# A change to a kernel

A Trainium2 kernel in Tile for eight cores. Each change is traced through the code before it is run; then its result is given, and at the end why.

## The inputs

From the reference program:

~~~python
D_MODEL = 1024
BATCH = 1
SEQ = 1024
DEPTH = 2
N_MEM = 256
A_HEADS = 4
A_QK_DIM = 64
A_V_DIM = 2 * A_QK_DIM
A_QK_COLS = A_HEADS * 2 * A_QK_DIM
A_WIDTH = A_HEADS * A_V_DIM
POOL_WINDOWS = (2, 4, 8, 16)
POOL_GROUPS = len(POOL_WINDOWS)
POOL_GROUP_DIM = (D_MODEL // 2) // POOL_GROUPS
POOL_WIDTH = POOL_GROUPS * POOL_GROUP_DIM
EVEN_IN = 2 * A_QK_COLS + A_WIDTH + POOL_WIDTH
EVEN_MIX = A_WIDTH + POOL_WIDTH
CONV_WIDTH = 3
CONV_DIM = D_MODEL
X_HEADS = 4
X_HEAD_DIM = D_MODEL // X_HEADS
D_FF = 4 * D_MODEL
REL_BUCKETS = 32
REL_MAX_EXACT = REL_BUCKETS // 2
REL_MAX_DIST = 128
Q_BLOCK = 128
N_EVEN = (DEPTH + 1) // 2
N_ODD = DEPTH // 2
EPS = 1e-6
kernel_name = "hybrid_diffattn_pool_shortconv_trunk"
_drawn_inputs = setup_float32
def setup_float32(seed: int = 0) -> dict:
    key = jax.random.key(0)
    ks = iter(jax.random.split(key, 32))
    f32 = jnp.float32
    def nrm(shape, scale):
        return jax.random.normal(next(ks), shape, f32) * scale
    def gain(shape):
        return 1.0 + nrm(shape, 0.02)
    return {
        "x": nrm((BATCH, SEQ, D_MODEL), 1.0),
        "mem": nrm((BATCH, N_MEM, D_MODEL), 1.0),
        "rel_bias": nrm((REL_BUCKETS, A_HEADS), 0.5),
        "mem_norm_g": gain((D_MODEL,)),
        "norm_mix_g": gain((DEPTH, D_MODEL)),
        "norm_xattn_g": gain((DEPTH, D_MODEL)),
        "norm_mlp_g": gain((DEPTH, D_MODEL)),
        "final_norm_g": gain((D_MODEL,)),
        "ab_w_in": nrm((N_EVEN, D_MODEL, EVEN_IN), D_MODEL ** -0.5),
        "ab_w_out": nrm((N_EVEN, EVEN_MIX, D_MODEL), EVEN_MIX ** -0.5),
        "lambda_q1": nrm((N_EVEN, A_QK_DIM), 0.1),
        "lambda_k1": nrm((N_EVEN, A_QK_DIM), 0.1),
        "lambda_q2": nrm((N_EVEN, A_QK_DIM), 0.1),
        "lambda_k2": nrm((N_EVEN, A_QK_DIM), 0.1),
        "subln_g": gain((N_EVEN, A_V_DIM)),
        "pool_w": nrm((N_EVEN, POOL_GROUPS, POOL_GROUP_DIM, POOL_GROUP_DIM), POOL_GROUP_DIM ** -0.5),
        "pool_scale": 1.0 + nrm((N_EVEN, POOL_WIDTH), 0.1),
        "conv_w_in": nrm((N_ODD, D_MODEL, 3 * CONV_DIM), D_MODEL ** -0.5),
        "conv_w": nrm((N_ODD, CONV_WIDTH, CONV_DIM), CONV_WIDTH ** -0.5),
        "conv_w_out": nrm((N_ODD, CONV_DIM, D_MODEL), CONV_DIM ** -0.5),
        "xattn_wq": nrm((DEPTH, D_MODEL, D_MODEL), D_MODEL ** -0.5),
        "xattn_wkv": nrm((DEPTH, D_MODEL, 2 * D_MODEL), D_MODEL ** -0.5),
        "xattn_wo": nrm((DEPTH, D_MODEL, D_MODEL), D_MODEL ** -0.5),
        "mlp_w1": nrm((DEPTH, D_MODEL, D_FF), D_MODEL ** -0.5),
        "mlp_w2": nrm((DEPTH, D_FF, D_MODEL), D_FF ** -0.5),
    }
def setup_float32(seed=0):
    import zlib
    import numpy as np
    out = dict(_drawn_inputs(seed))
    spreads = {}
    factors = {'mem_norm_g': 8.0,
     'norm_xattn_g': 8.0,
     'final_norm_g': 8.275,
     'lambda_q1': 8.0,
     'subln_g': 4.846,
     'norm_mlp_g': 2.817}
    for name, (base, spread) in spreads.items():
        noise = np.random.default_rng([zlib.crc32(name.encode()), seed]).standard_normal(out[name].shape)
        drawn = base * np.exp(spread * noise) if base else spread * noise
        out[name] = __import__('jax').numpy.asarray(drawn.astype(out[name].dtype))
    for name, factor in factors.items():
        out[name] = (out[name] * factor).astype(out[name].dtype)
    return out
def setup_inputs():
    return {k: jnp.asarray(v).astype(jnp.bfloat16) for k, v in setup_float32(0).items()}
~~~

## The kernel

This version passes the check below. Parts that the changes do not touch are left out, as marked.

~~~python
import math
import ml_dtypes
import numpy as np
import concourse.bass as bass
from concourse import mybir
from concourse.replica_groups import get_cc_xor_peer_info
BF = mybir.dt.bfloat16
FP = mybir.dt.float16
F32 = mybir.dt.float32
FR = mybir.dt.float32r
ACT = mybir.ActivationFunctionType
ALU = mybir.AluOpType
AX = mybir.AxisListType
G8 = [list(range(8))]
EPS = 1e-6
NEG = -1.0e30
def input_shard_spec():
    return {
        "mlp_w1": (None, None, "hbm"),
        "mlp_w2": (None, "hbm", None),
        "conv_w": (None, None, "hbm"),
        "conv_w_out": (None, "hbm", None),
        "mem": (None, "hbm", None),
        "xattn_wq": (None, None, ("core_a", "core_b")),
        "xattn_wo": (None, ("core_a", "core_b"), None),
    }
def _bucket(n):
    if n < 16:
        return n
    v = np.float32(np.log(np.float32(n) / np.float32(16))) / np.float32(math.log(8.0)) * np.float32(16)
    return min(16 + int(v), 31)
def _bias_table():
    e = np.zeros((33, 384), np.float32)
    for i in range(384):
        d = 255 - i
        if d < 0:
            e[32, i] = 1.0
        else:
            e[_bucket(d), i] += 8.0
            e[31, i] -= 8.0
    return e.astype(ml_dtypes.bfloat16)
def _bands():
    b = np.zeros((4, 128, 3, 128), np.float32)
    for g, w in enumerate((2, 4, 8, 16)):
        for t in range(128):
            for s in range(max(0, t - w + 1), t + 1):
                b[g, s, 0, t] = 1.0 / w
                b[g, s, 2, t] = 1.0 / min(t + 1, w)
            for s in range(t - w + 1, 0):
                b[g, s + 128, 1, t] = 1.0 / w
            b[g, t, 0, t] -= 1.0
            b[g, t, 2, t] -= 1.0
    return b.reshape(4, 128, 384).astype(np.float16)
def kernel(tc, ins, outs):
# ... lines 55 to 57 left out
    with ExitStack() as ctx:
        cp = ctx.enter_context(tc.tile_pool(name="const", bufs=1))
        ring = ctx.enter_context(tc.tile_pool(name="ring", bufs=6))
        wk = ctx.enter_context(tc.tile_pool(name="work", bufs=2))
        big = ctx.enter_context(tc.tile_pool(name="big", bufs=1))
        psB = ctx.enter_context(tc.tile_pool(name="psB", bufs=2, space=bass.MemoryType.PSUM))
        psT = ctx.enter_context(tc.tile_pool(name="psT", bufs=2, space=bass.MemoryType.PSUM))
        psA_ = tc.tile_pool(name="psA", bufs=2, space=bass.MemoryType.PSUM)
        psA = psA_.__enter__()
        dp = ctx.enter_context(tc.tile_pool(name="dr", bufs=1, space=bass.MemoryType.DRAM))
        SP, POOL = mybir.EngineType.SP, mybir.EngineType.Pool
        ctx.enter_context(tc.manual_schedule(engines={SP, POOL}))
        def after(inst, dep):
            tc.add_manual_dep(
                inst.ins,
                dep.ins.name,
                mybir.DependencyInfo(mybir.DependencyClass.Sync, mybir.DependencyReason.DATA),
                reason="DMA queue order",
            )
        def to_pair(cc, sem, dst, src):
            for arm in tc.SwitchCoreId([POOL]):
                p = get_cc_xor_peer_info(arm.logical, 1, node_id_4=arm.node_id_4)
                q = get_cc_xor_peer_info(arm.logical ^ 1, 1, node_id_4=arm.node_id_4)
                cc.remote_dma(dst, src, remote_sem=sem, pid=p.peer_pid, routing_id=p.peer_routing_id, dma_engine_mask=p.peer_dma_mask)
                cc.wait_inc(sem, bin(q.peer_dma_mask).count("1"), acquire=[dst])
        def to_first(cc, dst, src):
            for arm in tc.SwitchCoreId([POOL]):
                rank = arm.logical % 8
                first = arm.logical - rank
                if rank:
                    p = get_cc_xor_peer_info(arm.logical, rank, node_id_4=arm.node_id_4)
                    cc.remote_dma(dst[:, rank, :], src, remote_sem=cc.sems[rank // 4], pid=p.peer_pid, routing_id=p.peer_routing_id, dma_engine_mask=p.peer_dma_mask)
                else:
                    cc.wait_entry_barrier(synchronizes=[dst[:, 1:8, :]])
                    for z, ranks in enumerate((range(1, 4), range(4, 8))):
                        masks = [get_cc_xor_peer_info(first + r, r, node_id_4=arm.node_id_4).peer_dma_mask for r in ranks]
                        cc.wait_inc(cc.sems[z], sum(bin(m).count("1") for m in masks), acquire=[dst[:, ranks.start : ranks.stop, :]])
        def pa():
            return psA.tile([128, 1024], F32, tag="A", name="pA")
        def pair():
            return [psC.tile([128, 512], F32, tag="C", name="pC") for _ in range(2)]
        def pb():
            return psB.tile([128, 512], F32, tag="B", name="pB")
        def pt(dt=FP):
            return psT.tile([128, 1024], dt, tag="T", name="pT")
# ... lines 103 to 105 left out
        wz = cp.tile([128, 512], BF, name="wz")
        nc.vector.memset(wz[:], 0.0)
        def warm(ps, n):
            for _ in range(n):
                nc.tensor.matmul(ps[:, 0:512], lhsT=wz[:, 0:128], rhs=wz[:], start=True, stop=True)
        rows1 = cp.tile([16, 128], BF, name="rows1")
        rows2 = cp.tile([128, 128], BF, name="rows2")
        nc.vector.memset(rows2[:], 0.0)
        ident = cp.tile([128, 128], BF, name="ident_s")
        nc.sync.dma_start(out=ident[:], in_=ident_d[:, :])
        nc.sync.dma_start(out=rows1[0:16, :], in_=ins["norm_mix_g"].rearrange("l (k p) -> (l k) p", p=128))
        xs4 = big.tile([128, 4, 1024], BF, tag="sr", name="xs4")
        xts = [wk.tile([128, 1024], BF, tag="xt", name=f"xt{t}", bufs=4)[:] for t in range(4)] + [xs4[:, t, :] for t in range(4)]
        def xload(t):
            nc.sync.dma_start(out=xts[t], in_=ins["x"][0, t * 128 : (t + 1) * 128, :])
# ... lines 121 to 124 left out
        relc = cp.tile([32, 1], BF, name="relc")
        nc.gpsimd.dma_start(out=relc[:], in_=ins["rel_bias"][:, bass.ds(head, 1)])
        ebias = cp.tile([33, 384], BF, name="ebias_s")
# ... lines 128 to 139 left out
        band = cp.tile([128, 384], FP, name="band")
        nc.gpsimd.dma_start(out=band[:], in_=band_d[bass.ds(head, 1), :, :].rearrange("o p n -> (o p) n"))
        poolw = cp.tile([64, 128], BF, name="poolw")
        nc.gpsimd.dma_start(out=poolw[:], in_=ins["pool_w"][0].rearrange("g c d -> (g c) d")[bass.ds(pid * 64, 64), :])
        w_in = ins["ab_w_in"][0].rearrange("(k p) n -> p k n", p=128)
        LO = slice(64, 320)
        wr = big.tile([128, 8, 320], BF, tag="t3", name="wr")
        whi = big.tile([128, 8, 320], FP, tag="t6", name="whi")
        wlo = big.tile([128, 8, 256], BF, tag="e4a", name="wlo")
# ... lines 149 to 159 left out
            def part(i):
                if i == 0:
                    nc.sync.dma_start(out=wq3, in_=ins["xattn_wq"][l].rearrange("(k p) n -> p k n", p=128))
                elif i == 1:
                    nc.sync.dma_start(out=wk3[:, :, 0:256], in_=wkv[:, :, bass.ds(head * 256, 256)])
                elif i == 2:
                    nc.sync.dma_start(out=wk3[:, :, 256:512], in_=wkv[:, :, bass.ds(head * 256 + 1024, 256)])
                else:
                    nc.sync.dma_start(out=wo3, in_=ins["xattn_wo"][l].rearrange("(k p) n -> p k n", p=128))
            return part, wq3, wk3, wo3
        identh = cp.tile([128, 128], FP, name="identh")
        nc.vector.tensor_copy(identh[:], ident[:])
        identr = cp.tile([128, 128], FR, name="identr")
        nc.vector.tensor_copy(identr[:], ident[:])
        identf = cp.tile([128, 128], F32, name="identf")
        nc.vector.tensor_copy(identf[:], ident[:])
        onesf = cp.tile([128, 128], F32, name="onesf")
        nc.vector.memset(onesf[:], 1.0)
        epst = cp.tile([128, 1], F32, name="epst")
        nc.vector.memset(epst[:], EPS)
        nc.scalar.preload_act_table_set("natural_log_exp_and_others")
        def rsqrt(dst, src):
            nc.scalar.activation(dst, src, ACT.Ln, bias=epst[:])
            nc.scalar.activation(dst, dst, ACT.Exp, scale=-0.5)
        gT1 = cp.tile([128, 16], F32, name="gT1")
        gT = cp.tile([128, 128], F32, name="gT")
        def gcol(r, n=8):
            src = gT1 if r < 16 else gT
            return src[:, r : r + n].unsqueeze(2).to_broadcast([128, n, 128])
        def table_g_t(wqT, wq3, d):
            ps = pt(BF)
            for k in range(8):
                nc.tensor.transpose(ps[:, k * 128 : (k + 1) * 128], wq3[:, k, d * 128 : (d + 1) * 128], ident[:])
            nc.vector.tensor_copy(wqT[:, d, :], ps[:])
        def table_g_a(l, wq3):
            wqT = wk.tile([128, 2, 1024], FP, tag="wqT", name="wqT", bufs=1)
            for d in range(2):
                table_g_t(wqT, wq3, d)
            return [wqT]
        def table_g_k(l, wk3, g):
# ... lines 200 to 207 left out
            kT_ = wk.tile([128, 2, 2, 128], FP, tag="kvT", name="kT_")
# ... lines 209 to 213 left out
        def table_g_b(l, g):
            wqT, kT_ = g
            gg = wk.tile([128, 1024], FP if l else FR, tag="xt" if l else "gg", name="gg", bufs=4 if l else 1)
            nz = 2 if l == 0 else 1
            for c in range(2):
                gps = pb()
                for k in range(4):
                    for d in range(2):
                        for z in range(nz):
                            nc.tensor.matmul(
                                gps[:, k * 128 : (k + 1) * 128],
                                lhsT=wqT[:, d, (4 * c + k) * 128 : (4 * c + k + 1) * 128],
                                rhs=kT_[:, z, d, :],
                                start=(d == 0 and z == 0),
                                stop=(d == 1 and z == nz - 1),
                            )
                nc.vector.tensor_tensor(
                    out=gg[:, c * 512 : (c + 1) * 512].rearrange("p (k t) -> p k t", k=4),
                    in0=gps[:].rearrange("p (k t) -> p k t", k=4),
                    in1=gcol(16 + 8 * l + 4 * c, 4),
                    op=ALU.mult,
                )
            return gg
        def table_v(l, wk3, vps=None):
            vps = vps or pb()
            for d in range(2):
                for k in range(8):
                    nc.tensor.matmul(vps[:, d * 128 : (d + 1) * 128], lhsT=wk3[:, k, 256 + d * 128 : 384 + d * 128], rhs=memT[:, k, :], start=(k == 0), stop=(k == 7))
            vT_ = wk.tile([128, 2, 2, 128], FP, tag="kvT", name="vT_")[:, 0]
            nc.scalar.copy(vT_, vps[:, 0:256].rearrange("p (d t) -> p d t", d=2))
            return vT_
        def table_u(l, vT_, wo3):
            gu = wk.tile([128, 1024], FP, tag="gu", name="gu")
            for c in range(2):
                ups = pb()
                for d in range(2):
                    nc.tensor.matmul(ups[:], lhsT=vT_[:, d, :], rhs=wo3[:, d, c * 512 : (c + 1) * 512], start=(d == 0), stop=(d == 1))
                nc.scalar.copy(gu[:, c * 512 : (c + 1) * 512], ups[:])
            return gu
        h = big.tile([128, 1024], F32, name="h")
        def small(name):
            return wk.tile([128, 1], F32, tag=name, name=name, bufs=2)[:]
        def scaled(name, a, mul):
            t = small(name)
            nc.vector.tensor_scalar(out=t, in0=a, scalar1=mul, scalar2=None, op0=ALU.mult)
            return t
        def prescale(q, src=None):
            hs = wk.tile([128, 1024], F32, tag="msr", name="hs", bufs=1)
            nc.vector.tensor_scalar(out=hs[:], in0=h[:] if src is None else src, scalar1=q, scalar2=None, op0=ALU.mult)
            return hs
        def gather(dst, src, stream, dep=None):
            with tc.collective(replica_groups=G8, shared_outs=[dst], sems=1, stream=stream) as cc:
                if dep is not None:
                    after(nc.gpsimd.nop(), dep)
                inc = cc.remote_dma_broadcast_einops(dst, src[:], remote_sem=cc.sems[0], repeat="R p f -> S p R f")
                sent = nc.gpsimd.nop()
                cc.wait_inc(cc.sems[0], inc, acquire=[dst])
            return sent
        qkT = big.tile([128, 2, 1024], FR, tag="qr", name="qkT")
        qT = qkT[0:64, 0, :]
        kT = qkT[0:64, 1, :]
        vaug = big.tile([128, 8, 130], FP, tag="e4b", name="vaug")
        uu = big.tile([128, 8, 64], FP, name="uu")
        nc.vector.tensor_copy(vaug[:, :, 128:130], onesf[:, 0:16].rearrange("p (a b) -> p a b", b=2))
        memT = big.tile([128, 8, 128], FP, name="memT")
        meml = wk.tile([128, 8, 128], FP, tag="hTp", name="meml", bufs=1)
        PE, ACTE, DVE = mybir.EngineType.PE, mybir.EngineType.Activation, mybir.EngineType.DVE
        ctx.enter_context(tc.manual_schedule(engines={PE, ACTE, DVE}))
        xTs, r2s = {}, {}
        def xpose(c):
            xT = xTs[c] = ring.tile([128, 8, 256], BF, tag="w", name="xT")
            for s in range(2):
                ps = pt(BF)
                for k in range(8):
                    nc.tensor.transpose(ps[:, k * 128 : (k + 1) * 128], xts[2 * c + s][:, k * 128 : (k + 1) * 128], ident[:])
                nc.vector.tensor_copy(xT[:, :, s * 128 : (s + 1) * 128], ps[:].rearrange("p (k t) -> p k t", k=8))
        def square(src, acc):
            junk = wk.tile([128, 1024], BF, tag="junk", name="junk", bufs=1)
            return nc.scalar.activation(junk[:], src, ACT.Square, scale=1.0 / 32, accum_out=acc)
        def stats(c):
            ss2 = wk.tile([128, 2], F32, tag="ss2", name="ss2")
            square(xts[2 * c], ss2[:, 0:1])
            sq = square(xts[2 * c + 1], ss2[:, 1:2])
            r2s[c] = wk.tile([128, 2], F32, tag="r2", name="r2", bufs=4)
            rsqrt(r2s[c][:], ss2[:])
            return sq
        def vu_mm(c, vps, z):
            for s in range(2):
                for k in range(8):
                    n = (0, 64)[z]
                    nc.tensor.matmul(vps[s][:, n:192], lhsT=xTs[c][:, k, s * 128 : (s + 1) * 128], rhs=(whi[:, k, 0:192], wlo[:, k, 0:128])[z], start=(z == 0 and k == 0), stop=(z == 1 and k == 7))
        def vu_out(c, vps, ss=range(2)):
            for s in ss:
                t = 2 * c + s
                nc.scalar.activation(vaug[:, t, 0:128], vps[s][:, 64:192], ACT.Copy, scale=r2s[c][:, s : s + 1])
                nc.scalar.activation(uu[:, t, :], vps[s][:, 0:64], ACT.Copy, scale=r2s[c][:, s : s + 1])
        def qk_mm(c, qk, z):
            for k in range(8):
                nc.tensor.matmul(qk[:, 0:256], lhsT=(whi[:, k, 192:320], wlo[:, k, 128:256])[z], rhs=xTs[c][:, k, :], start=(z == 0 and k == 0), stop=(z == 1 and k == 7))
        def qk_out(c, qk):
            for s in range(2):
                nc.tensor.matmul(qk[:, 512 + s * 128 : 640 + s * 128], lhsT=r2s[c][:, s : s + 1].to_broadcast([128, 128]), rhs=identf[:], start=True, stop=True)
            rB = wk.tile([128, 256], F32, tag="zr", name="rB")
            nc.scalar.copy(rB[:], qk[:, 512:768])
            cs = slice(c * 256, (c + 1) * 256)
            nc.vector.tensor_tensor(out=qT[:, cs], in0=qk[0:64, 0:256], in1=rB[0:64, :], op=ALU.mult)
            nc.vector.tensor_tensor(out=kT[:, cs], in0=qk[64:128, 0:256], in1=rB[64:128, :], op=ALU.mult)
        def proj(c):
            vps = [pb(), pb()]
            vu_mm(c, vps, 0)
            vu_mm(c, vps, 1)
            vu_out(c, vps)
        def proj2(c):
            qk = pa()
            qk_mm(c, qk, 0)
            qk_mm(c, qk, 1)
            qk_out(c, qk)
        def scores(i):
# ... lines 332 to 342 left out
            mx = wk.tile([128, 1], F32, tag="mx", name="mx")
            nc.vector.tensor_reduce(out=mx[:], in_=sps[:, 0:nk], axis=AX.X, op=ALU.max)
            nm = wk.tile([128, 1], F32, tag="nm", name="nm")
            nc.vector.tensor_scalar(out=nm[:], in0=mx[:], scalar1=-0.125, scalar2=None, op0=ALU.mult)
            return sps, nm
        def expo(i, sps, nm):
            nk = (i + 1) * 128
            pr = wk.tile([128, 1024], FP, tag="xt", name="PR", bufs=4)
            nc.scalar.activation(pr[:, 0:nk], sps[:, 0:nk], ACT.Exp, bias=nm[:], scale=0.125)
            return pr
        def flip(i, pr):
# ... lines 354 to 357 left out
            pT_ = wk.tile([128, 1024], FP, tag="PT", name="PT")
# ... lines 359 to 366 left out
        snd_ = big.tile([128, 8, 192], F32, tag="t3", name="snd")
        snd, sndy = snd_[:, :, 0:128], snd_[:, :, 128:192].bitcast(FP)
        def values(i, pT_):
            ops = pb()
            for j in range(i + 1):
                nc.tensor.matmul(ops[:, 0:130], lhsT=pT_[:, j * 128 : (j + 1) * 128], rhs=vaug[:, j, :], start=(j == 0), stop=(j == i))
            rl = wk.tile([128, 1], F32, tag="rl", name="rl")
            nc.vector.reciprocal(rl[:], ops[:, 128:129])
            return nc.vector.tensor_scalar(out=snd[:, i, :], in0=ops[:, 0:128], scalar1=rl[:], scalar2=None, op0=ALU.mult)
        ptb = big.tile([64, 1024], FP, tag="on", name="ptb")
        def pool_a():
            pps = pa()
            for t in range(8):
                ts_ = slice(t * 128, (t + 1) * 128)
                bm = band[:, 256:384] if t == 0 else band[:, 0:128]
                nc.tensor.matmul(pps[0:64, ts_], lhsT=uu[:, t, :], rhs=bm, start=True, stop=(t == 0))
                if t:
                    nc.tensor.matmul(pps[0:64, ts_], lhsT=uu[:, t - 1, :], rhs=band[:, 128:256], start=False, stop=True)
            nc.scalar.copy(ptb[:, 0:512], pps[0:64, 0:512])
            nc.vector.tensor_copy(ptb[:, 512:1024], pps[0:64, 512:1024])
        def pool_b():
            yps = pa()
            for c in range(2):
                nc.tensor.matmul(yps[:, c * 512 : (c + 1) * 512], lhsT=poolw[:], rhs=ptb[:, c * 512 : (c + 1) * 512], start=True, stop=True)
            y3 = yps[:].rearrange("p (s t) -> p s t", s=8)
            nc.scalar.activation(sndy, y3, ACT.Copy, scale=gT[:, 81:82])
        def load_half(ap, c, name):
            w = ring.tile([128, 4096], BF, tag="w", name=name)
            w3 = w[:].rearrange("p (k n) -> p k n", k=4)
            return w3, nc.sync.dma_start(out=w3, in_=ap[c * 512 : (c + 1) * 512, :].rearrange("(k p) n -> p k n", p=128))
        def load_cols(ap, c0, name):
            w = ring.tile([128, 4096], BF, tag="w", name=name)
            w3 = w[:].rearrange("p (k n) -> p k n", k=8)
            return w3, nc.sync.dma_start(out=w3, in_=ap.rearrange("(k p) n -> p k n", p=128)[:, :, c0 : c0 + 512])
# ... lines 401 to 406 left out
        for cols in (slice(0, 192), slice(192, 320)):
# ... lines 408 to 410 left out
            nc.vector.tensor_tensor(out=whi[:, 0:4, cols], in0=wr[:, 0:4, cols], in1=gT1[:, 0:4].unsqueeze(2).to_broadcast([128, 4, n]), op=ALU.mult)
        def low(ks):
            for k in ks:
                nc.vector.scalar_tensor_tensor(out=wlo[:, k], in0=wr[:, k, LO], scalar=gT1[:, k : k + 1], in1=whi[:, k, LO], op0=ALU.mult, op1=ALU.subtract)
        vps0 = [pb(), pb()]
        vu_mm(0, vps0, 0)
        relb = cp.tile([33, 128], BF, name="relb")
        nc.vector.memset(relb[:], NEG)
        relf = cp.tile([32, 1], F32, name="relf")
# ... lines 420 to 424 left out
        bvec = cp.tile([128, 2, 384], BF, name="bvec")
        nc.vector.tensor_copy(bvec[:, 0, :], bps[:, 0:384])
        nc.vector.tensor_tensor(out=bvec[:, 1, :], in0=bps[:, 0:384], in1=bvec[:, 0, :], op=ALU.subtract)
        bdr = dp.tile([2, 128, 384], BF, name="bdr")
        nc.gpsimd.dma_start(out=bdr[:].rearrange("z p n -> p z n"), in_=bvec[:])
        biasT = cp.tile([128, 2, 256], BF, name="biasT")
# ... lines 431 to 434 left out
        mt = wk.tile([128, 1024], BF, tag="gu", name="mt")
        nc.sync.dma_start(out=mt[:], in_=ins["mem"][0])
        tw0_ = big.tile([128, 2, 4096], BF, tag="allu", name="tw0_")
# ... lines 438 to 453 left out
        def score(i):
            prs[i] = expo(i, *scores(i))
        def turn(i):
            pts[i] = flip(i, prs[i])
# ... lines 458 to 460 left out
        ssm = wk.tile([128, 1], F32, tag="ss", name="ssm", bufs=4)
        square(mt[:], ssm[:])
        rm = wk.tile([128, 1], F32, tag="rm", name="rm")
        rsqrt(rm[:], ssm[:])
        proj2(1)
        ms = wk.tile([128, 1024], FR, tag="msr", name="ms", bufs=1)
# ... lines 467 to 474 left out
        lamp = cp.tile([128, 2], F32, name="lamp")
        nc.vector.tensor_tensor(out=lamp[:], in0=gT[:, 82:84], in1=gT[:, 84:86], op=ALU.mult)
        mf = wk.tile([128, 8, 128], F32, tag="msr", name="mf", bufs=1)
        g0 = [wk.tile([128, 2, 1024], FP, tag="wqT", name="wqT0", bufs=1)]
        def mem_T(c):
            mps = pb()
            b = slice(4 * c, 4 * c + 4)
            for k in range(4 * c, 4 * c + 4):
                nc.tensor.matmul(mps[:, (k - 4 * c) * 128 : (k - 4 * c + 1) * 128], lhsT=ms[:, k * 128 : (k + 1) * 128], rhs=identr[:], start=True, stop=True)
            nc.vector.tensor_tensor(out=mf[:, b], in0=mps[:].rearrange("p (k t) -> p k t", k=4), in1=gcol(48 + 4 * c, 4), op=ALU.mult)
            nc.scalar.copy(memT[:, b], mf[:, b])
# ... lines 486 to 502 left out
        allg = big.tile([128, 8, 1024], FR, tag="allg", name="allg")
# ... lines 504 to 510 left out
        lame = cp.tile([128, 2], F32, name="lame")
        nc.scalar.activation(lame[:], lps[:, 0:2], ACT.Exp)
        neglam = cp.tile([128, 1], F32, name="neglam")
# ... lines 514 to 537 left out
        xo = big.tile([128, 1024], BF, tag="t2", name="xo")
# ... lines 539 to 541 left out
        tw1 = table_weights(1, ring.tile([128, 4096], BF, tag="w", name="wqo"), ring.tile([128, 4096], BF, tag="w", name="wkk")[:])
# ... lines 543 to 545 left out
        g1 = [wk.tile([128, 2, 1024], FP, tag="wqT", name="wqT1", bufs=1)]
# ... lines 547 to 550 left out
        psC = ctx.enter_context(tc.tile_pool(name="psC", bufs=4, space=bass.MemoryType.PSUM))
        rcv = big.tile([128, 8, 192], F32, tag="qr", name="rcv")
# ... lines 553 to 555 left out
        allu = big.tile([128, 8, 1024], FP, tag="allu", name="allu")
        gather(allu[:], gu0, "ag")
        dconv = big.tile([128, 12, 128], FP, tag="t6", name="dconv")
        for i in range(12):
            nc.gpsimd.tensor_scalar(out=dconv[:, i, :], in0=ident[:], scalar1=gT[:, 56 + i : 57 + i], scalar2=None, op0=ALU.mult)
        mixT = wk.tile([128, 8, 128], FP, tag="hT", name="mixT")
        r4 = rcv[:, :, 0:128].rearrange("p (h m) f -> p h m f", m=2)
        ry4 = rcv[:, :, 128:192].bitcast(FP).rearrange("p (h m) f -> p h m f", m=2)
        od = wk.tile([128, 4, 128], F32, tag="zr", name="od")
# ... lines 565 to 569 left out
        osq = wk.tile([128, 4, 128], F32, tag="zr", name="osq")
        oss = big.tile([128, 4], F32, name="oss")
# ... lines 572 to 574 left out
        ps = pair()
        def mix_mm(ks, start, stop):
            for c in range(2):
                for k in ks:
                    nc.tensor.matmul(ps[c][:], lhsT=mixT[:, k, :], rhs=(wob, woa)[k // 4][:, k % 4, c * 512 : (c + 1) * 512], start=(start and k == ks[0]), stop=(stop and k == ks[-1]))
        mix_mm((4, 5, 6, 7), True, False)
        on = big.tile([128, 4, 128], FR, tag="on", name="on")
        nc.vector.tensor_tensor(out=on[:], in0=od[:], in1=oss[:].unsqueeze(2).to_broadcast([128, 4, 128]), op=ALU.mult)
        ops_ = pb()
        for k in range(4):
            nc.tensor.matmul(ops_[:, k * 128 : (k + 1) * 128], lhsT=on[:, k, :], rhs=identr[:], start=True, stop=True)
        nc.vector.tensor_scalar(
            out=mixT[:, 0:4, :], in0=ops_[:, 0:512].rearrange("p (k t) -> p k t", k=4), scalar1=gT[:, 80:81], scalar2=0.8, op0=ALU.mult, op1=ALU.mult
        )
        table_g_t(g1[0], tw1[1], 1)
        mix_mm((0, 1, 2, 3), False, True)
        table_g_k(1, tw1[2], g1)
        def next_T(make_hb, grow, fr=False):
            hb = wk.tile([128, 1024], FR if fr else FP, tag="msr" if fr else "xt", name="hb", bufs=1 if fr else 4)
            hT = wk.tile([128, 8, 128], FR if fr else FP, tag="gg" if fr else "hT", name="hT", bufs=1 if fr else 2)
            tps = []
            ss = wk.tile([128, 2], F32, tag="ss2", name="ssh")
            def squares(c):
                junk = wk.tile([128, 1024], BF, tag="junk", name="junk", bufs=1)
                nc.scalar.activation(junk[:, half(c)], hb[:, half(c)], ACT.Square, scale=1.0 / 32, accum_out=ss[:, c : c + 1])
            for c in range(2):
                make_hb(hb, c)
                if fr:
                    squares(c)
                tp = pb() if fr else pt()
                for k in range(4):
                    o, i = slice(k * 128, (k + 1) * 128), slice((4 * c + k) * 128, (4 * c + k + 1) * 128)
                    if fr:
                        nc.tensor.matmul(tp[:, o], lhsT=hb[:, i], rhs=identr[:], start=True, stop=True)
                    else:
                        nc.tensor.transpose(tp[:, o], hb[:, i], identh[:])
                tps.append(tp)
                if c == 0 and not fr:
                    for k in range(4):
                        o = slice(k * 128, (k + 1) * 128)
                        if grow is not None:
                            nc.scalar.activation(hT[:, k, :], tp[:, o], ACT.Copy, scale=(gT1 if grow < 16 else gT)[:, grow + k : grow + k + 1])
                        elif k == 0:
                            nc.scalar.copy(hT[:, 0:4, :], tp[:, 0:512].rearrange("p (k t) -> p k t", k=4))
            for c in range(2):
                d, p3 = hT[:, 4 * c : 4 * c + 4, :], tps[c][:, 0:512].rearrange("p (k t) -> p k t", k=4)
                if not fr:
                    squares(c)
                    if c == 0:
                        continue
                if grow is not None:
                    nc.vector.tensor_tensor(out=d, in0=p3, in1=gcol(grow + 4 * c, 4), op=ALU.mult)
                elif fr and c:
                    nc.scalar.copy(d, p3)
                else:
                    nc.vector.tensor_copy(d, p3)
            return hT, ss
        def half(c):
            return slice(c * 512, (c + 1) * 512)
        def under(ps, mq, hs):
            def make(hb, c):
                nc.vector.scalar_tensor_tensor(out=hb[:, half(c)], in0=ps[c][:], scalar=mq, in1=hs[:, half(c)], op0=ALU.mult, op1=ALU.add)
            return make
        def add_h(ps, pre, m=None):
            for c in range(2):
                if m is None:
                    nc.vector.tensor_tensor(out=h[:, half(c)], in0=ps[c][:], in1=pre[:, half(c)], op=ALU.add)
                else:
                    nc.vector.scalar_tensor_tensor(out=h[:, half(c)], in0=ps[c][:], scalar=m, in1=pre[:, half(c)], op0=ALU.mult, op1=ALU.add)
        def rstd_h():
            ss = wk.tile([128, 2], F32, tag="ss2", name="ssh")
            for c in range(2):
                cs = slice(c * 512, (c + 1) * 512)
                junk = wk.tile([128, 1024], BF, tag="junk", name="junk", bufs=1)
                nc.scalar.activation(junk[:, cs], h[:, cs], ACT.Square, scale=1.0 / 32, accum_out=ss[:, c : c + 1])
                if c == 0:
                    eb = small("eb")
                    nc.vector.tensor_scalar(out=eb, in0=ss[:, 0:1], scalar1=EPS, scalar2=None, op0=ALU.add)
            r = small("rq")
            nc.scalar.activation(r, ss[:, 1:2], ACT.Ln, bias=eb)
            nc.scalar.activation(r, r, ACT.Exp, scale=-0.5)
            return r
        def rho_of(ss, q):
            eb = small("eb")
            if q is None:
                nc.vector.tensor_scalar(out=eb, in0=ss[:, 0:1], scalar1=EPS, scalar2=None, op0=ALU.add)
            else:
                nc.vector.tensor_scalar(out=eb, in0=q, scalar1=q, scalar2=EPS, op0=ALU.mult, op1=ALU.mult)
                nc.vector.tensor_tensor(out=eb, in0=eb, in1=ss[:, 0:1], op=ALU.add)
            r = small("rho")
            nc.scalar.activation(r, ss[:, 1:2], ACT.Ln, bias=eb)
            nc.scalar.activation(r, r, ACT.Exp, scale=-0.5)
            return r
        def xattn(l, hT, ss, q, allg, allu, complete_h, filler=None):
            rho = rho_of(ss, q)
            sps = [pb(), pb()]
            for c in range(2):
                for k in range(8):
                    nc.tensor.matmul(sps[c][:], lhsT=hT[:, k, :], rhs=allg[:, 4 * c : 4 * c + 4, k * 128 : (k + 1) * 128], start=(k == 0), stop=(k == 7))
            pT8 = wk.tile([128, 8, 128], FP, tag="pT8", name="pT8", bufs=1)
            exs, lss, pns = [], [], []
            for c in range(2):
                sp = sps[c]
                mx = wk.tile([128, 2], F32, tag="xmx", name="xmx")
                nc.vector.tensor_reduce(out=mx[:], in_=sp[:].rearrange("p (a m) -> p a m", a=2), axis=AX.X, op=ALU.max)
                if c == 0:
                    ne = scaled("ne", rho, -1.0 / 16)
                    e = scaled("re", rho, 1.0 / 16)
                nb = wk.tile([128, 2], F32, tag="xnb", name="xnb")
                nc.vector.tensor_scalar(out=nb[:], in0=mx[:], scalar1=ne, scalar2=None, op0=ALU.mult)
                ex = wk.tile([128, 512], FP, tag="xex", name="xex")
                ls = wk.tile([128, 2], F32, tag="xls", name="xls")
                for a in range(2):
                    nc.scalar.activation(ex[:, a * 256 : (a + 1) * 256], sp[:, a * 256 : (a + 1) * 256], ACT.Exp, bias=nb[:, a : a + 1], scale=e, accum_out=ls[:, a : a + 1])
                exs.append(ex)
                lss.append(ls)
            q2 = small("q2")
            if q is None:
                nc.vector.tensor_scalar(out=q2, in0=rho, scalar1=1.0 / 16, scalar2=None, op0=ALU.mult)
            else:
                nc.vector.tensor_scalar(out=q2, in0=rho, scalar1=q, scalar2=1.0 / 16, op0=ALU.mult, op1=ALU.mult)
            if filler is not None:
                filler()
            ps = pair()
            if filler is None:
                warm(ps[0], 7)
            def weigh(c):
                rl = wk.tile([128, 2], F32, tag="xrl", name="xrl")
                nc.vector.reciprocal(rl[:], lss[c][:])
                pn = wk.tile([128, 512], FP, tag="xpn", name="xpn")
                for a in range(2):
                    nc.vector.tensor_scalar(out=pn[:, a * 256 : (a + 1) * 256], in0=exs[c][:, a * 256 : (a + 1) * 256], scalar1=rl[:, a : a + 1], scalar2=None, op0=ALU.mult)
                pns.append(pn)
            def turn8(c):
                tp = pt()
                for k in range(4):
                    nc.tensor.transpose(tp[:, k * 128 : (k + 1) * 128], pns[c][:, k * 128 : (k + 1) * 128], identh[:])
                nc.vector.tensor_copy(pT8[:, 4 * c : 4 * c + 4, :], tp[:, 0:512].rearrange("p (k t) -> p k t", k=4))
            def attend(n, ks):
                for k in ks:
                    nc.tensor.matmul(ps[n][:], lhsT=pT8[:, k, :], rhs=allu[:, k, half(n)], start=(k == 0), stop=(k == 7))
            weigh(0)
            turn8(0)
            weigh(1)
            attend(0, range(4))
            turn8(1)
            complete_h()
            hs = prescale(q2)
            attend(1, range(4))
            attend(0, range(4, 8))
            attend(1, range(4, 8))
            return ps, q2, hs
        def exchange(make):
            hTp = wk.tile([128, 8, 128], FP, tag="hTp", name="hTp", bufs=1)
            with tc.collective(replica_groups=G8, shared_outs=[hTp[:]], sems=1, stream="px", alternate_barrier_sems=True) as cc:
                hT, ss = make()
                to_pair(cc, cc.sems[0], hTp[:], hT[:])
            return hT, hTp, ss
        def swap_sums(theirs, mine):
            prt = big.tile([128, 2, 512], FP, tag="sr", name="prt")
            rp = big.tile([128, 2, 512], FP, tag="qr", name="rp")
            with tc.collective(replica_groups=G8, shared_outs=[rp[:]], sems=1, stream="px", alternate_barrier_sems=True) as cc:
                ps = theirs()
                nc.scalar.copy(prt[:, 0, :], ps[0][:])
                nc.vector.tensor_copy(prt[:, 1, :], ps[1][:])
                to_pair(cc, cc.sems[0], rp[:], prt[:])
            return mine(), rp[:].rearrange("p n f -> p (n f)")
        def mlp(l, x_ps, q, hs, w1s, mid=None, between=None, loads=None):
            while len(w1s) < 4:
                w1s.append(load_cols(ins["mlp_w1"][l], len(w1s) * 512, "w1c")[0])
            hT, hTp, ss = exchange(lambda: next_T(under(x_ps, q, hs), 32 + 8 * l))
            add_h(x_ps, h)
            aT = [big.tile([128, 16, 128], FP, tag=t, name="aT") for t in ("e4a", "e4b")]
            def first(c, s):
                z = pb()
                src = (hT, hTp)[s]
                for f in range(4):
                    for k in range(8):
                        nc.tensor.matmul(z[:, f * 128 : (f + 1) * 128], lhsT=w1s[c][:, k, f * 128 : (f + 1) * 128], rhs=src[:, k, :], start=(k == 0), stop=(k == 7))
                zr = wk.tile([128, 512], F32, tag="zr", name="zr")
                res = nc.scalar.activation(zr[:], z[:], ACT.Relu)
                z3 = zr[:].rearrange("p (k t) -> p k t", k=4)
                nc.vector.tensor_tensor(out=aT[s][:, 4 * c : 4 * c + 4, :], in0=z3, in1=z3, op=ALU.mult)
                return res
            after(nc.sync.nop(), first(0, 0))
            w2a = big.tile([128, 2, 4, 1024], BF, tag="allu", name="w2a")
            w2s = [w2a[:, c] for c in range(2)]
            for c in range(2):
                nc.sync.dma_start(out=w2s[c], in_=ins["mlp_w2"][l][c * 512 : (c + 1) * 512, :].rearrange("(k p) n -> p k n", p=128))
            for c in range(2, 4):
                w, last_w2 = load_half(ins["mlp_w2"][l], c, "w2c")
                w2s.append(w)
            if mid is not None:
                mid()
            first(1, 0)
            first(0, 1)
            rho = rho_of(ss, q)
            m = small("m")
            nc.vector.tensor_tensor(out=m, in0=rho, in1=rho, op=ALU.mult)
            for c in range(1, 4):
                if c < 3:
                    first(c + 1, 0)
                first(c, 1)
            if between is not None:
                between(last_w2)
            def second(s):
                ps = pair()
                for n in range(2):
                    for k in range(16):
                        mm = nc.tensor.matmul(ps[n][:], lhsT=aT[s][:, k, :], rhs=w2s[k // 4][:, k % 4, n * 512 : (n + 1) * 512], start=(k == 0), stop=(k == 15))
                        if s == 0 and n == 0 and k == 7 and loads is not None:
                            after(nc.sync.nop(), mm)
                            loads()
                return ps
            ps, rp = swap_sums(lambda: second(1), lambda: second(0))
            for c in range(2):
                cs = slice(c * 512, (c + 1) * 512)
                nc.vector.scalar_tensor_tensor(out=h[:, cs], in0=rp[:, cs], scalar=m, in1=h[:, cs], op0=ALU.mult, op1=ALU.add)
            add_h(ps, h, m)
        def conv():
            r = rstd_h()
            def make(hb, c):
                if c == 0:
                    warm(pb(), 8)
                nc.vector.tensor_scalar(out=hb[:, half(c)], in0=h[:, half(c)], scalar1=r, scalar2=None, op0=ALU.mult)
            src = exchange(lambda: next_T(make, 8))
            q = scaled("q2", r, 1.0 / 16)
            zx = big.tile([128, 2, 4, 130], FP, tag="t3", name="zx")
            bT = big.tile([128, 2, 4, 128], FP, tag="mixT", name="bT")
            byT = wk.tile([128, 2, 4, 128], FP, tag="hT", name="byT")
            def third(wc, s, then=None):
                p = pb()
                for f in range(4):
                    for k in range(8):
                        mm = nc.tensor.matmul(p[:, f * 128 : (f + 1) * 128], lhsT=wc[:, k, f * 128 : (f + 1) * 128], rhs=src[s][:, k, :], start=(k == 0), stop=(k == 7))
                    if f == 1 and then is not None:
                        after(nc.sync.nop(), mm)
                        then()
                return p
            edge = big.tile([128, 16], FP, name="edge")
            hal = big.tile([128, 10, 16], FP, name="hal")
            nc.vector.memset(hal[:, 0:2, :], 0.0)
            with tc.collective(replica_groups=G8, shared_outs=[hal[:, 2:10, :]], sems=1, stream="halo") as cc:
                for s in range(2):
                    pc = third(wcs[0], s, more_loads if s == 0 else None)
                    cs_ = wk.tile([128, 512], F32, tag="zr", name="zr")
                    nc.scalar.copy(cs_[:], pc[:])
# ... lines 822 to 830 left out
            def gate(s):
                p = third(wcs[2], s)
                nc.scalar.copy(bT[:, s], p[:].rearrange("p (k t) -> p k t", k=4))
            def taps(s):
                slot, e0 = ((pid + 2 * par, 8), (pid + 2 - 2 * par, 0))[s]
                nc.vector.tensor_copy(zx[:, s, :, 0:2], hal[:, bass.ds(slot, 1), e0 : e0 + 8].rearrange("p o (k t) -> p (o k) t", t=2))
                yp = pb()
                for k in range(4):
                    for i in range(3):
                        nc.tensor.matmul(yp[:, k * 128 : (k + 1) * 128], lhsT=dconv[:, i * 4 + k, :], rhs=zx[:, s, k, i : i + 128], start=(i == 0), stop=(i == 2))
                nc.vector.tensor_tensor(out=byT[:, s], in0=yp[:].rearrange("p (k t) -> p k t", k=4), in1=bT[:, s], op=ALU.mult)
            def conv_out(s):
                ps = pair()
                for c in range(2):
                    for k in range(4):
                        nc.tensor.matmul(ps[c][:], lhsT=byT[:, s, k, :], rhs=wcs[3][:, k, c * 512 : (c + 1) * 512], start=(k == 0), stop=(s == 1 and k == 3))
                return ps
            def theirs():
                gate(1)
                taps(1)
                gate(0)
                taps(0)
                return conv_out(1)
            def mine():
                return conv_out(0)
            hs = prescale(q)
            ps, rp = swap_sums(theirs, mine)
            for c in range(2):
                nc.tensor.matmul(ps[c][:], lhsT=identh[:], rhs=rp[:, half(c)], start=False, stop=True)
            return ps, q, hs
        def first_hb(hb, c):
            nc.vector.tensor_tensor(out=hb[:, half(c)], in0=ps[c][:], in1=xo[:, half(c)], op=ALU.add)
        hT, ss = next_T(first_hb, None, True)
        gg1 = table_g_b(1, g1)
        tv = []
        x_ps, q, hs = xattn(0, hT, ss, None, allg, allu, lambda: add_h(ps, xo), lambda: tv.append(table_v(1, tw1[2])))
        tabs = []
        def gather1(dep):
            both = big.tile([128, 2, 8, 1024], FP, tag="allg", name="both")
            gather(both[:, 0], gg1, "ag", dep)
            tabs.append(both)
        par = pid % 2
        wcs, w1b = [], []
        def load_conv(c0):
            w = ring.tile([128, 4096], BF, tag="w", name="wcc")[:].rearrange("p (k n) -> p k n", k=8)
            nc.sync.dma_start(out=w, in_=ins["conv_w_in"][0].rearrange("(k p) n -> p k n", p=128)[:, :, bass.ds(par * 512 + c0, 512)])
            wcs.append(w)
        def conv_loads():
            load_conv(1024)
            load_conv(2048)
        def more_loads():
            load_conv(0)
            wcs.append(load_half(ins["conv_w_out"][0], 0, "wco")[0])
        gf = cp.tile([128, 1024], BF, name="gf")
        def w1_loads(cs):
            for c in cs:
                w1b.append(load_cols(ins["mlp_w1"][1], c * 512, "w1c")[0])
        def last_loads():
            w1_loads(range(2, 4))
            nc.sync.dma_start(out=gf[:], in_=ins["final_norm_g"].rearrange("(o n) -> o n", o=1).to_broadcast([128, 1024]))
        gu1 = []
        mlp(0, x_ps, q, hs, w1a, lambda: gu1.append(table_u(1, tv[0], tw1[3])), gather1, conv_loads)
        ps, q, hs = conv()
        after(nc.sync.nop(), gather(tabs[0][:, 1], gu1[0], "ag"))
        last_loads()
        warm(pb(), 4)
        hT, ss = next_T(under(ps, q, hs), None)
        iq = small("iq")
        nc.vector.reciprocal(iq, q)
        def conv_h():
            for c in range(2):
                nc.vector.scalar_tensor_tensor(out=h[:, half(c)], in0=hs[:, half(c)], scalar=iq, in1=ps[c][:], op0=ALU.mult, op1=ALU.add)
        x_ps, q2, hs2 = xattn(1, hT, ss, q, tabs[0][:, 0], tabs[0][:, 1], conv_h)
        mlp(1, x_ps, q2, hs2, w1b)
        every = big.tile([128, 8, 1024], BF, tag="allg", name="every")
        nc.gpsimd.memset(every[:], 0.0)
        y = wk.tile([128, 1024], BF, tag="hT", name="y")
        with tc.collective(replica_groups=G8, shared_outs=[every[:]], sems=2, stream="fin") as cc:
            r = rstd_h()
            hg = wk.tile([128, 1024], F32, tag="msr", name="hg", bufs=1)
            for c in range(2):
                nc.vector.tensor_tensor(out=hg[:, half(c)], in0=h[:, half(c)], in1=gf[:, half(c)], op=ALU.mult)
            nc.scalar.activation(y[:, half(0)], hg[:, half(0)], ACT.Copy, scale=r)
            nc.vector.tensor_scalar(out=y[:, half(1)], in0=hg[:, half(1)], scalar1=r, scalar2=None, op0=ALU.mult)
            to_first(cc, every, y[:])
        ov = out[0].rearrange("(r p) f -> p r f", p=128)
# ... lines 917 to 920 left out
~~~

## The check

Each version is built for the chip and then run in the instruction-level simulator with its race detector on. The run must end, and the outputs must be finite and agree with the reference within bounds. A version can fail by a data race, a semaphore race, a deadlock, NaN or inf, wrong values, a read of memory that it has not written, or a refusal by the build. The simulator fills memory that was never written with NaN and refuses most reads of bytes that still belong to an earlier tile. Tile gives a tile its slot at its first write; tiles of one tag take their slots in the order in which the code first writes them, while other ready work may be reordered; a deadlock over slots is found when the kernel is built.

## Change 1, to the kernel above

~~~diff
--- before.py
+++ after.py
@@ -635,8 +635,8 @@
             def make(hb, c):
                 nc.vector.scalar_tensor_tensor(out=hb[:, half(c)], in0=ps[c][:], scalar=mq, in1=hs[:, half(c)], op0=ALU.mult, op1=ALU.add)
             return make
-        def add_h(ps, pre, m=None):
-            for c in range(2):
+        def add_h(ps, pre, m=None, cs=range(2)):
+            for c in cs:
                 if m is None:
                     nc.vector.tensor_tensor(out=h[:, half(c)], in0=ps[c][:], in1=pre[:, half(c)], op=ALU.add)
                 else:
@@ -716,10 +716,14 @@
             weigh(0)
             turn8(0)
             weigh(1)
+            complete_h(0)
             attend(0, range(4))
             turn8(1)
-            complete_h()
-            hs = prescale(q2)
+            hs = wk.tile([128, 1024], F32, tag="msr", name="hs", bufs=1)
+            for c in range(2):
+                if c:
+                    complete_h(1)
+                nc.vector.tensor_scalar(out=hs[:, half(c)], in0=h[:, half(c)], scalar1=q2, scalar2=None, op0=ALU.mult)
             attend(1, range(4))
             attend(0, range(4, 8))
             attend(1, range(4, 8))
@@ -863,7 +867,7 @@
         hT, ss = next_T(first_hb, None, True)
         gg1 = table_g_b(1, g1)
         tv = []
-        x_ps, q, hs = xattn(0, hT, ss, None, allg, allu, lambda: add_h(ps, xo), lambda: tv.append(table_v(1, tw1[2])))
+        x_ps, q, hs = xattn(0, hT, ss, None, allg, allu, lambda c: add_h(ps, xo, None, (c,)), lambda: tv.append(table_v(1, tw1[2])))
         tabs = []
         def gather1(dep):
             both = big.tile([128, 2, 8, 1024], FP, tag="allg", name="both")
@@ -897,9 +901,8 @@
         hT, ss = next_T(under(ps, q, hs), None)
         iq = small("iq")
         nc.vector.reciprocal(iq, q)
-        def conv_h():
-            for c in range(2):
-                nc.vector.scalar_tensor_tensor(out=h[:, half(c)], in0=hs[:, half(c)], scalar=iq, in1=ps[c][:], op0=ALU.mult, op1=ALU.add)
+        def conv_h(c):
+            nc.vector.scalar_tensor_tensor(out=h[:, half(c)], in0=hs[:, half(c)], scalar=iq, in1=ps[c][:], op0=ALU.mult, op1=ALU.add)
         x_ps, q2, hs2 = xattn(1, hT, ss, q, tabs[0][:, 0], tabs[0][:, 1], conv_h)
         mlp(1, x_ps, q2, hs2, w1b)
         every = big.tile([128, 8, 1024], BF, tag="allg", name="every")
~~~

### Trace

1. The diff, in order.
 - `add_h` gains `cs=range(2)` and loops over it. It touches `h` and PSUM halves `ps[c]`.
 - `xattn`: `complete_h(0)` now stands between `weigh(1)` and `attend(0, range(4))`. `complete_h()` and `prescale(q2)` go, replaced by a new tile `hs` (tag "msr", `bufs=1`, [128, 1024] F32) and a loop over two halves, with `complete_h(1)` inside at c = 1.
 - Layer 0 call: the lambda takes `c` and calls `add_h(ps, xo, None, (c,))`.
 - `conv_h` takes `c` and does one half: it reads the kernel-level `hs` and `ps[c]`, and writes `h`.
 - No semaphore, collective or DMA line changes.

2. `add_h`. With the default `cs`, the callers `add_h(x_ps, h)` and `add_h(ps, h, m)` in `mlp` still run c = 0, 1. With `(0,)` and `(1,)`, each call writes `h[:, 0:512]` or `h[:, 512:1024]`. Positional order is `ps, pre, m, cs`; the call passes `None` as `m`, so the `tensor_tensor` branch runs. This closes.

3. Layer 0, values. Does `complete_h(0)` find its operands? The lambda's `ps` is the kernel-level pair from `ps = pair()`, filled by `mix_mm((0, 1, 2, 3), False, True)` before `next_T(first_hb, None, True)`. The name is rebound only at `ps, q, hs = conv()`, after this call returns. `xo` was already read by `first_hb`. The `hs` loop reads `h[:, half(0)]` after call 0 and `h[:, half(1)]` after call 1, so each half is written before it is read. `q2` is written before `filler()`, ahead of the loop. This closes.

4. PSUM in `xattn`. Could the earlier `complete_h(0)` collide with `attend`? `psC` has four buffers: the caller's pair takes two and `ps = pair()` inside takes two. `ps[0]` of the caller is a different tile, hence a different bank, from the one that `attend(0, range(4))` writes. The Trainium skill's PSUM page makes bank and quadrant the unit of collision, and separate banks do not meet. The operands are legal too: one PSUM tensor input per VectorE instruction, with the other input in SBUF. This closes.

5. Layer 0, the "msr" slot. Who holds the single slot when the new `hs` is first written? The last holder is `hb` of `next_T(first_hb, None, True)`, tag "msr" since `fr` is true. Its readers are the two `squares(c)` and the eight matmuls against `identr`, all issued inside `next_T`, before `xattn` starts. Neither call of layer 0's `complete_h` reads it: they read `ps` and `xo`. On DVE the order is: write `hs[0:512]`, `complete_h(1)`, write `hs[512:1024]`. The slot is free without needing anything later on DVE. This closes for l = 0.

6. Layer 0, lifetime afterwards. `hs` returns to the kernel and is read by `under(x_ps, q, hs)` inside `mlp(0, ...)`. Both halves are written by then. The next "msr" tile is the `prescale(q)` in `conv`, after those reads. This closes.

7. Layer 1, the "msr" slot. Is the previous holder still needed? In `conv`, `hs = prescale(q)` takes "msr" with `bufs=1`, and `return ps, q, hs` hands it to `ps, q, hs = conv()`. Then `next_T(under(ps, q, hs), None)` reads both halves. Its own `hb` uses tag "xt", since `fr` is False, so it does not take the slot. Next `conv_h(c)` reads `in0=hs[:, half(c)]`. Inside `conv_h` the name `hs` is the kernel-level one; the `hs` assigned in `xattn` is a separate local, and the call binds its result to `hs2`. So `conv_h` still reads conv's tile, call it H1, and the new tile is H2, same tag, same single slot.

8. The DVE instruction order in layer 1, from the new lines:
 - `complete_h(0)`: reads H1[:, 0:512], writes `h[:, 0:512]`.
 - the copy in `turn8(1)`.
 - c = 0: `tensor_scalar(out=hs[:, half(0)] ...)`, the first write of H2.
 - c = 1: `complete_h(1)`: reads H1[:, 512:1024], writes `h[:, 512:1024]`.
 - c = 1: writes H2[:, 512:1024].
 In the old code both reads of H1 came before `prescale` made the first write of H2.

9. Can H2 get its slot at the c = 0 write? Tile gives the slot at the first write, and "msr" has one slot, held by H1. H1's release depends on all its accessors, and one of them is `complete_h(1)`, which is later in the code. So the c = 0 write waits for `complete_h(1)`.

10. Can `complete_h(1)` be moved ahead of that write? `ctx.enter_context(tc.manual_schedule(engines={PE, ACTE, DVE}))` is entered before any of this and holds for the rest of the kernel, so DVE instructions keep the written order. Both are `nc.vector` instructions, so `complete_h(1)` stands behind the c = 0 write. The cycle is: H2's first write needs H1's release, which needs `complete_h(1)`, which needs H2's first write to have gone. No other engine can break it.

11. Could H1 and H2 occupy different slots? `prescale` uses `tag="msr"`, `bufs=1`, and the new line repeats both; the tag is shared by name. The other "msr" tiles (`ms`, `mf`, `hb` with `fr`, `hg`) share the same slot too. There is no second slot.

12. Would the fault appear as overwritten data instead? That would need Tile to hand out the slot with an accessor of H1 outstanding. Release generation covers every accessor of the tile, so H1's bytes are not reassigned early. The fault therefore ends as a slot deadlock, found at build, not as a wrong value or a stale read.

13. Remaining places. `hs2` is consumed by `mlp(1, x_ps, q2, hs2, w1b)` after both halves. `iq` is written before the call. The missing lines of `conv` do not bear on this: its `hs = prescale(q)` and the return are printed.

14. Weighing. Layer 0 is clean. In layer 1 the first half of the new "msr" tile is written before the last read of the old one, on one engine kept in written order, with one slot. The cycle is certain on every schedule, and the build's scheduling meets it before anything runs. The forecast is a deadlock over slots.

Verdict before the run: it deadlocks (chance of passing: 3 in 100).

### Result

The version deadlocked.

~~~text
concourse.bass_interp.DeadlockException: Deadlock detected!
Tile hs_6291 (needed by I-6292, InstTensorScalarPtr from kernel.py::726) is waiting for a slot of tag 'msr' of pool 'work' (bufs=1); all of that tag's slots are held by hs_5016.
If the tiles on a line above must be live at the same time, raise bufs= for their tag or give some of them another tag.
Core 0, ins I-6293, InstTensorScalarPtr from kernel.py::905 deadlocked waiting for instruction I-6292, InstTensorScalarPtr from kernel.py::726 to start in instruction I-6293
Core 0, ins I-6294, InstTensorScalarPtr from kernel.py::726 deadlocked waiting for instruction I-6293, InstTensorScalarPtr from kernel.py::905 to complete in instruction I-6294
Core 0, ins I-6313, InstTensorScalarPtr from kernel.py::636 deadlocked waiting for instruction I-6292, InstTensorScalarPtr from kernel.py::726 to complete in instruction I-6313
Core 0, ins I-6313, InstTensorScalarPtr from kernel.py::636 deadlocked waiting for instruction I-6294, InstTensorScalarPtr from kernel.py::726 to start in instruction I-6313
Core 0, ins I-6315, InstMatmult from kernel.py::610 deadlocked waiting for instruction I-6313, InstTensorScalarPtr from kernel.py::636 to complete in instruction I-6315
Core 0, ins I-6316, InstMatmult from kernel.py::610 deadlocked waiting for instruction I-6313, InstTensorScalarPtr from kernel.py::636 to complete in instruction I-6316
Core 0, ins I-6316, InstMatmult from kernel.py::610 deadlocked waiting for instruction I-6315, InstMatmult from kernel.py::610 to start in instruction I-6316
Core 0, ins I-6317, InstMatmult from kernel.py::610 deadlocked waiting for instruction I-6316, InstMatmult from kernel.py::610 to start in instruction I-6317
Core 0, ins I-6317, InstMatmult from kernels/til
~~~

## Trying a fix

Steps 8 to 10 found this fault: hs_6291 is H2 and hs_5016 is H1. I-6292 (line 726) needs the 'msr' slot, while I-6293 (line 905) reads H1 behind it. H2 needs another slot; "gg", with equal bytes and no live holder, keeps the interleaving.

~~~diff
--- before.py
+++ after.py
@@ -720,5 +720,5 @@
             attend(0, range(4))
             turn8(1)
-            hs = wk.tile([128, 1024], F32, tag="msr", name="hs", bufs=1)
+            hs = wk.tile([128, 1024], F32, tag="gg", name="hs", bufs=1)
             for c in range(2):
                 if c:
~~~

In layer 0 the "gg" slot comes from hT, whose last readers are the score matmuls, issued before hs is written. In layer 1 it comes from layer 0's hs, last read in mlp(0). H1 stays in "msr" until complete_h(1) has read it. Both tiles take 4096 bytes per partition, so the space total stays equal. The remaining risk is a use of "gg" in left-out lines, which is unlikely this late. Chance of passing: 94 in 100.

The patched version passed the check.

The run confirms that a slot apart from "msr" cures the deadlock, though the patched version was not run on a chip. It keeps every half call and gives up nothing in the printed lines: in layer 0 `weigh(1)` already depends on the score matmuls that read `hT`, the earlier holder of "gg". The forecast guessed that no left-out line uses "gg" late; the pass shows no conflict there. No other printed place needs mending.

## Why change 1 failed

The deciding rule comes from the slot rule under "The check" and from the code: a tile takes its slot at its first write, `bufs=1` gives one slot, and DVE order is fixed here. Before the change, `complete_h()` made both reads of conv's tile ahead of `prescale(q2)`, which made the first write of the new one.

On a chip. The build stops while the instructions are being ordered, so no program exists and nothing reaches a chip.

The trace in hindsight. Steps 8 to 10 decided it, and they hold.

Step 10 took the order from `manual_schedule` by its name alone; the message's "I-6293 ... waiting for instruction I-6292 ... to start" settles that. Step 9's release rule is borne out by `hs_5016` still holding the slot. Step 12's answer, a deadlock and not overwritten data, is borne out too.

Layer 0's clean bill in steps 3, 5 and 6 fits the patched version, which keeps those half calls, although its new tile takes the "gg" slot there.

To carry over. When a whole-tile read followed by a write into a successor tile of the same tag with `bufs=1` is split into halves that alternate on an engine kept in written order, check that the old tile's last read still precedes the new tile's first write, including reads made through closures such as `conv_h`.
